# A change to a kernel

A Trainium2 kernel in Tile. Each change is traced through the code before it is run; then its result is given, and at the end why.

## The inputs

From the reference program:

~~~python
D_MODEL = 1024
BATCH = 1
SEQ = 1024
DEPTH = 1
CHUNK = 64
RET_HEADS = 4
RET_QK_DIM = 256
RET_V_DIM = 256
RET_QK = RET_HEADS * RET_QK_DIM
RET_V = RET_HEADS * RET_V_DIM
POOL_WINDOWS = (2, 4, 8, 16)
POOL_GROUPS = 4
POOL_GROUP_DIM = 256
POOL_WIDTH = POOL_GROUPS * POOL_GROUP_DIM
N_BRANCH = 2
IN_WIDTH = 2 * RET_QK + 2 * RET_V + POOL_WIDTH + N_BRANCH * D_MODEL
D_FF = 2816
ROPE_BASE = 10000.0
NORM_EPS = 1e-6
FFN_RES_WEIGHT = 0.5
kernel_name = "hybrid_retention_pool_macaron"
_drawn_inputs = setup_inputs
def setup_inputs(seed: int = 0) -> dict:
    key = jax.random.key(seed)
    ks = jax.random.split(key, 20)
    f32 = jnp.float32
    def nrm(k, shape, fan_in):
        return jax.random.normal(k, shape, f32) * (fan_in ** -0.5)
    def gain(k, shape):
        return 1.0 + 0.02 * jax.random.normal(k, shape, f32)
    return {
        "x": jax.random.normal(ks[0], (BATCH, SEQ, D_MODEL), f32),
        "norm_ffn1": gain(ks[1], (DEPTH, D_MODEL)),
        "ffn1_w_in": nrm(ks[2], (DEPTH, D_MODEL, 2 * D_FF), D_MODEL),
        "ffn1_w_out": nrm(ks[3], (DEPTH, D_FF, D_MODEL), D_FF),
        "norm_mix": gain(ks[4], (DEPTH, D_MODEL)),
        "w_in": nrm(ks[5], (DEPTH, D_MODEL, IN_WIDTH), D_MODEL),
        "gate_bias": 0.02 * jax.random.normal(ks[6], (DEPTH, N_BRANCH, D_MODEL), f32),
        "pool_w": nrm(ks[7], (DEPTH, POOL_GROUPS, POOL_GROUP_DIM, POOL_GROUP_DIM), POOL_GROUP_DIM),
        "pool_scale": gain(ks[8], (DEPTH, POOL_WIDTH)),
        "w_ret_up": nrm(ks[9], (DEPTH, RET_V, D_MODEL), RET_V),
        "w_pool_up": nrm(ks[10], (DEPTH, POOL_WIDTH, D_MODEL), POOL_WIDTH),
        "w_out": nrm(ks[11], (DEPTH, D_MODEL, D_MODEL), D_MODEL),
        "norm_ffn2": gain(ks[12], (DEPTH, D_MODEL)),
        "ffn2_w_in": nrm(ks[13], (DEPTH, D_MODEL, 2 * D_FF), D_MODEL),
        "ffn2_w_out": nrm(ks[14], (DEPTH, D_FF, D_MODEL), D_FF),
        "norm_final": gain(ks[15], (D_MODEL,)),
    }
def setup_inputs(seed=0):
    import zlib
    import numpy as np
    out = dict(_drawn_inputs(seed))
    spreads = {}
    factors = {'norm_ffn1': 5.562,
     'norm_mix': 3.919,
     'gate_bias': 8.0,
     'pool_scale': 20.9,
     'norm_ffn2': 21.38,
     'norm_final': 8.187}
    for name, (base, spread) in spreads.items():
        noise = np.random.default_rng([zlib.crc32(name.encode()), seed]).standard_normal(out[name].shape)
        drawn = base * np.exp(spread * noise) if base else spread * noise
        out[name] = __import__('jax').numpy.asarray(drawn.astype(out[name].dtype))
    for name, factor in factors.items():
        out[name] = (out[name] * factor).astype(out[name].dtype)
    return out
~~~

## The kernel

This version passes the check below.

~~~python
from collections import deque
from contextlib import ExitStack, contextmanager
from itertools import chain
import numpy as np
import concourse.bass as bass
from concourse import mybir
from concourse._compat import with_exitstack
F32 = mybir.dt.float32
F32R = mybir.dt.float32r
AF = mybir.ActivationFunctionType
ALU = mybir.AluOpType
ADD, SUB, MUL = ALU.add, ALU.subtract, ALU.mult
P = 128
S = 1024
D = 1024
KT = D // P
H = S // 2
DFF = 2816
FT = DFF // P
FH = FT // 2
NH = 4
HD = 256
CHUNK = 64
EPS = 1e-6
V_FFN1, V_MIX, V_FFN2, V_FINAL, V_SCALE, V_B0, V_B1 = (i * KT for i in range(7))
NV = 7 * KT
C_ID, C_ONE, C_CNT, C_KDEC, C_QDEC = 0, P, 2 * P, 2 * P + 64, 2 * P + 80
NC = 2 * P + 96
N_MV, N_T4, N_RAW, N_WT, N_TL, N_C2 = 28, 9, 4, 5, 3, 10
LOOK = 4
class Flow:
    def __init__(self):
        self.back, self.rate = deque(), 2
    def run(self, steps):
        ahead = deque()
        for step in chain(steps, [None] * LOOK):
            if step is not None:
                step[0]()
            ahead.append(step)
            if len(ahead) > LOOK:
                done = ahead.popleft()
                if done is not None:
                    done[1]()
                    self.some(self.rate)
    def some(self, n):
        while n and self.back:
            self.back.popleft()()
            n -= 1
    def until(self, ready):
        while not ready():
            self.back.popleft()()
    def add(self, *work):
        self.back.extend(work)
@with_exitstack
def block_kernel(ctx: ExitStack, tc, x, x_tok, vecs, f1_in, f1_out, w_in, pool_w, w_ret, w_pool, w_o,
                 f2_in, f2_out, rope, decay, consts, out):
    nc = tc.nc
    mm = nc.tensor.matmul
    tt = nc.vector.tensor_tensor
    stt = nc.vector.scalar_tensor_tensor
    act = nc.scalar.activation
    copy = nc.scalar.copy
    soon = tc.high_priority
    flow = Flow()
    cp = ctx.enter_context(tc.tile_pool(name="cp", bufs=1))
    sb = ctx.enter_context(tc.tile_pool(name="sb", bufs=1))
    ps = ctx.enter_context(tc.tile_pool(name="ps", bufs=8, space=bass.MemoryType.PSUM))
    dr = ctx.enter_context(tc.tile_pool(name="dr", bufs=1, space=bass.MemoryType.DRAM))
    def mv(name):
        return sb.tile([P, 2, H], F32R, tag="mv", bufs=N_MV, name=name)
    def wt(name):
        return sb.tile([P, 2, 4, P], F32R, tag="wt", bufs=N_WT, name=name)
    def raw(name):
        return sb.tile([P, S], F32, tag="raw", bufs=N_RAW, name=name)
    def tl(name):
        return sb.tile([P, S], F32, tag="tl", bufs=N_TL, name=name)
    def t4(name):
        return sb.tile([P, S], F32, tag="t4", bufs=N_T4, name=name)
    def c2(name):
        return sb.tile([P, H], F32, tag="c2", bufs=N_C2, name=name)
    def bank(name):
        return ps.tile([P, H], F32, tag="ps", name=name)
    def load(dst, src):
        nc.sync.dma_start(dst, src)
    def spill(name, n, width=S):
        return [dr.tile([P, width], F32, tag=f"{name}{i}", name=f"{name}{i}") for i in range(n)]
    def half(t, j):
        return t[:, j * H : (j + 1) * H]
    def flat(w, j, n=4):
        return w[:, j, :n].rearrange("p a b -> p (a b)")
    def split(hi, lo, src):
        copy(hi, src)
        tt(lo, src, hi.bitcast(F32), SUB)
    def split_scaled(hi, lo, src, by):
        act(hi, src, AF.Copy, scale=by)
        stt(lo, src, by, hi.bitcast(F32), MUL, SUB)
    def operand(src, name):
        m = mv(name)
        split(m[:, 0], m[:, 1], src)
        return m
    def weights(src, name):
        w = wt(name)
        n = src.shape[-1] // P
        split(flat(w, 0, n), flat(w, 1, n), src)
        return w
    def mm3(dst, w, m, start, stop):
        mm(dst, w[0], m[0], start=start, stop=False, skip_group_check=True)
        mm(dst, w[0], m[1], start=False, stop=False, skip_group_check=True)
        mm(dst, w[1], m[0], start=False, stop=stop, skip_group_check=True)
    def parts(m, at=slice(None)):
        return m[:, 0, at], m[:, 1, at]
    vec = cp.tile([P, NV], F32, name="vec")
    neg = cp.tile([P, NV], F32, name="neg")
    cst = cp.tile([P, NC], F32, name="cst")
    load(vec, vecs)
    warm = cp.tile([P, 1], F32, name="warm")
    nc.vector.memset(warm, 1.0)
    act(warm, warm, AF.Square)
    nc.vector.tensor_scalar(neg, vec, -1.0, None, MUL)
    ident, ones = cst[:, C_ID : C_ID + P], cst[:, C_ONE : C_ONE + P]
    def inverse_root(sums, n, name):
        m = sums.shape[-1]
        def st(k):
            return sb.tile([P, 8], F32, tag="st", bufs=10, name=f"{name}{k}")[:, :m]
        v, r0, r1, t = st("v"), st("r0"), st("r1"), st("t")
        nc.vector.tensor_scalar(v, sums, 1.0 / n, EPS, MUL, ADD)
        act(r0, v, AF.Sqrt)
        nc.vector.reciprocal(r1, r0)
        tt(t, r1, r1, MUL)
        tt(t, t, v, MUL)
        nc.vector.tensor_scalar(t, t, -0.5, 1.5, MUL, ADD)
        r = sb.tile([P, 8], F32, tag="rt", bufs=3, name=f"{name}r")[:, :m]
        tt(r, r1, t, MUL)
        return r
    def token_sums(ssq, tiles, name):
        sums = bank(f"{name}sum")
        for k, j in enumerate(tiles):
            mm(sums[:, k : k + 1], ssq[:, j * P : (j + 1) * P], ones[:, :1], start=k == 0, stop=True,
               skip_group_check=True)
        return sums[:, : len(tiles)]
    def spread(r, name):
        n = r.shape[-1]
        b = bank(f"{name}b")[:, : n * P]
        dg = c2(f"{name}dg")[:, : n * P]
        for j in range(n):
            nc.vector.tensor_scalar(dg[:, j * P : (j + 1) * P], ident, r[:, j : j + 1], None, MUL)
        mm(b, ones, dg, start=True, stop=True)
        return b
    class Norm:
        def __init__(self, name):
            self.name, self.ssq, self.seen = name, None, set()
        def square(self, mt, tokens, src):
            if self.ssq is None:
                self.ssq = t4(f"{self.name}ssq")
            dst = self.ssq[:, tokens]
            if tokens.start not in self.seen:
                act(dst, src, AF.Square)
                self.seen.update(range(tokens.start, tokens.stop, HD))
            else:
                q = c2(f"{self.name}q{mt}_{tokens.start}")[:, : tokens.stop - tokens.start]
                act(q, src, AF.Square)
                tt(dst, dst, q, ADD)
    class Next(Norm):
        def __init__(self, name, gain, keep=None):
            super().__init__(name)
            self.gain, self.keep = gain, keep
            self.M, self.tiles, self.t1s, self.rb = {}, {}, {}, None
        def quarter(self, mt, tokens, tile):
            src = tile[:, tokens]
            self.tiles[mt, tokens.start // H] = src
            if self.keep is not None:
                load(self.keep[mt][:, tokens], src)
            self.square(mt, tokens, src)
        def put(self, n, i, src, by=None):
            m = mv(f"{self.name}{n}{i}")
            if by is None:
                split(m[:, 0], m[:, 1], src)
            else:
                split_scaled(m[:, 0], m[:, 1], src, by)
            self.M[n, i] = m
        def g(self, mt, v=None):
            v = vec if v is None else v
            return v[:, self.gain + mt : self.gain + mt + 1]
        def r11(self, i):
            self.put("R11", i, self.tiles[i, 0], self.g(i))
        def r12(self, i):
            self.put("R12", i, self.tiles[i, 1], self.g(i))
        def r22(self, i):
            R22 = self.tiles[i + 4, 1]
            act(R22, R22, AF.Copy, scale=self.g(i + 4))
        def t2(self, i):
            R11, R12, R22 = self.tiles[i, 0], self.tiles[i, 1], self.tiles[i + 4, 1]
            t1 = self.t1s[i] = c2(f"{self.name}t1{i}")
            tt(t1, R12, R11, SUB)
            stt(R11, t1, self.g(i, neg), R22, MUL, ADD)
            self.put("T2", i, R11)
        def t1(self, i):
            self.put("T1", i, self.t1s.pop(i), self.g(i))
        def t3(self, i):
            R12, R22 = self.tiles[i, 1], self.tiles[i + 4, 1]
            stt(R12, R12, self.g(i, neg), R22, MUL, ADD)
            self.put("T3", i, R12)
        def r21(self, i):
            self.put("R21", i, self.tiles[i + 4, 0], self.g(i + 4))
        def p22(self, i):
            self.put("R22", i, self.tiles[i + 4, 1])
        def t4_(self, i):
            R21, T2 = self.tiles[i + 4, 0], self.tiles[i, 0]
            stt(R21, R21, self.g(i + 4), T2, MUL, SUB)
            self.put("T4", i, R21)
        def work(self, *steps):
            for f in steps:
                for i in range(4):
                    flow.add(lambda f=f, i=i: f(i))
        def stats(self, sums=None):
            def go():
                r = inverse_root(sums if sums is not None else token_sums(self.ssq, range(8), self.name), D, self.name)
                self.r_tok = r
                rb = t4(f"{self.name}rb")
                for q in range(2):
                    copy(half(rb, q), spread(r[:, 4 * q : 4 * q + 4], f"{self.name}{q}"))
                self.rb = rb
            flow.add(go)
        def operand(self, n, i):
            flow.until(lambda: (n, i) in self.M)
            return self.M[n, i]
        def rms(self):
            flow.until(lambda: self.rb is not None)
            return self.rb
    def strassen(nx, wa, wb, name, evac, end):
        t = {}
        def blocks():
            ra, rb = raw(f"{name}ra"), raw(f"{name}rb")
            load(ra, wa)
            load(rb, wb)
            t.update(L11=half(ra, 0), L12=half(ra, 1), L21=half(rb, 0), L22=half(rb, 1))
        def combine(n, a, b, op):
            t[n] = c2(f"{name}{n}")
            tt(t[n], t[a], t[b], op)
        def prep_w(n):
            def go():
                if n == "L11":
                    blocks()
                elif n == "S2":
                    combine("S1", "L21", "L22", ADD)
                    combine("S2", "S1", "L11", SUB)
                elif n == "S3":
                    combine("S3", "L11", "L21", SUB)
                elif n == "S4":
                    combine("S4", "L12", "S2", SUB)
                t["w", n] = weights(t[n], f"{name}w{n}")
            return go
        def prod(dst, w, m, start, stop):
            for i in range(4):
                mm3(t[dst], parts(t["w", w], i), parts(nx.operand(m, i)), start and i == 0, stop and i == 3)
        def u(n):
            t[n] = c2(f"{name}{n}")
            return t[n]
        def b1():
            t["a"] = bank(f"{name}a")
            prod("a", "L11", "R11", True, False)
            with soon():
                copy(u("p1"), t["a"])
        def b6():
            t["b"] = bank(f"{name}b")
            prod("b", "S2", "T2", True, False)
            with soon():
                tt(u("u2"), t["b"], t["p1"], ADD)
        def b5():
            t["c"] = bank(f"{name}c")
            prod("c", "S1", "T1", True, False)
        def b7():
            prod("b", "S3", "T3", False, False)
            with soon():
                tt(u("u3"), t["b"], t["p1"], ADD)
                evac((1, 1), t["c"], t["u3"])
        def b2():
            prod("a", "L12", "R21", False, True)
            with soon():
                evac((0, 0), t["a"], None)
        def b3():
            prod("c", "S4", "R22", False, True)
            with soon():
                evac((0, 1), t["c"], t["u2"])
        def b4():
            prod("b", "L22", "T4", False, True)
            with soon():
                evac((1, 0), t["b"], t["p1"])
            end()
        return [(prep_w("L11"), b1), (prep_w("S2"), b6), (prep_w("S1"), b5), (prep_w("S3"), b7),
                (prep_w("L12"), b2), (prep_w("S4"), b3), (prep_w("L22"), b4)]
    def in_turn(groups, order=range(7), first=2):
        groups = list(groups)
        steps = [g() for g in groups[:first]]
        for n in order:
            for g in steps:
                yield g[n]
        for g in groups[first:]:
            yield from g()
    def plain(M, nk, src, name, evac):
        t = {}
        for q in range(0, nk, 4):
            def prep(q=q):
                if q == 0:
                    t["raw"] = raw(f"{name}raw")
                    load(t["raw"][:, : nk * P], src)
                t[q] = weights(t["raw"][:, q * P : (q + 4) * P], f"{name}w{q}")
            def body(q=q):
                if q == 0:
                    t["dst"] = [bank(f"{name}d{j}") for j in range(2)]
                for i in range(4):
                    w = parts(t[q], i)
                    m = [parts(M(q + i)[j]) for j in range(2)]
                    first, final = q + i == 0, q + i == nk - 1
                    for j in range(2):
                        mm(t["dst"][j], w[0], m[j][0], start=first, stop=False)
                        mm(t["dst"][j], w[0], m[j][1], start=False, stop=False)
                    for j in range(2):
                        mm(t["dst"][j], w[1], m[j][0], start=False, stop=final)
                if q + 4 == nk:
                    evac(t["dst"])
            yield prep, body
    def ffn_in(nx, w, ops, name, start=None):
        R, T, B, T4 = ops
        hid = {}
        def group(g):
            gate_up = []
            def evac(which, in0, in1):
                if not gate_up:
                    new = tl if start and g == 0 else t4
                    gate_up.extend((new(f"{name}g{g}"), new(f"{name}u{g}")))
                tile, j = which
                dst = half(gate_up[tile], j)
                if in1 is not None:
                    tt(dst, in0, in1, ADD)
                elif nx.rb is not None:
                    tt(dst, in0, half(nx.rb, j), MUL)
                    return
                else:
                    copy(dst, in0)
                flow.add(lambda: tt(dst, dst, half(nx.rms(), j), MUL))
            def end():
                gate, up = gate_up
                def swish():
                    act(gate, gate, AF.Silu)
                def times(j):
                    tt(half(up, j), half(gate, j), half(up, j), MUL)
                flow.add(swish, lambda: times(0), lambda: times(1))
                hid[g] = up
                k = g % FH
                if g < FH:
                    return
                lo, hi, e = hid.pop(k), up, {}
                R11, R12, R21, R22 = half(lo, 0), half(lo, 1), half(hi, 0), half(hi, 1)
                def w1():
                    e["n"], e["m"] = t4(f"{name}n{k}"), c2(f"{name}m{k}")
                    tt(half(e["n"], 0), R12, R11, SUB)
                    tt(half(e["n"], 1), R22, R12, SUB)
                    load(B[k], e["n"])
                def w2():
                    tt(R12, R22, half(e["n"], 0), SUB)
                    load(R[k], lo)
                    load(T[k], hi)
                def w3():
                    tt(e["m"], R21, R12, SUB)
                    load(T4[k], e["m"])
                    done.add(k)
                flow.add(w1, w2, w3)
            if start and g == 0:
                return plain_group(nx, start, f"{name}{g}_", evac, end)
            return lambda: strassen(nx, w[g, 0], w[g, 1], f"{name}{g}_", evac, end)
        done = ops_done[name] = set()
        order = [g for k in range(FH) for g in (k, k + FH)]
        if start:
            return chain(group(0), in_turn((group(g) for g in order[1:]), (0, 4, 1, 2, 3, 5, 6)))
        return in_turn(group(g) for g in order)
    def plain_group(nx, blocks, name, evac, end):
        t, w = {}, {}
        def step(o, i, j):
            def prep():
                if j == 0:
                    w[o, i] = weights(blocks[2 * o + i], f"{name}w{o}{i}")
            def body():
                if i == 0:
                    t[o] = bank(f"{name}{o}{j}")
                for k in range(4):
                    mm3(t[o], parts(w[o, i], k), parts(nx.operand(("R11", "R12", "R21", "R22")[2 * i + j], k)),
                        i == 0 and k == 0, i == 1 and k == 3)
                if i == 1:
                    evac((o, j), t[o], None)
                    if (o, j) == (1, 1):
                        end()
            return prep, body
        return [step(o, i, j) for j in range(2) for i in range(2) for o in range(2)]
    ops_done = {}
    def ffn_out(ops, ready, w, res, name, sink, end, final=False):
        R, T, B, T4 = ops
        t, acc = {}, {}
        S1, S2, S3 = {}, {}, {}
        def kept(store, n, k):
            if k % 2 == 0:
                store[k // 2] = sb.tile([P, S], F32, tag="mv", bufs=N_MV, name=f"{name}{n}{k}")
            return half(store[k // 2], k % 2)
        def both(key, k, src):
            if k % 2 == 0:
                t[key] = (tl if key[0] != "L" else raw)(f"{name}{key}{k}")
                n = min(2, FH - k)
                for z in range(n):
                    load(half(t[key], z), src(k + z))
            return half(t[key], k % 2)
        def p1(k):
            flow.until(lambda: k in ready)
            r = tl(f"{name}r{k}")
            load(r, R[k])
            ra = raw(f"{name}ra{k}")
            load(ra, w[k, :, :S])
            if k == 6:
                for mt in range(KT):
                    acc[mt] = t4(f"{name}acc{mt}")
                    load(acc[mt], res[mt])
            t["x"] = half(ra, 0), half(ra, 1), both("L22a", k, lambda z: w[z, :, 2 * H : 3 * H])
            t["r"] = r
            return half(ra, 0), half(r, 0)
        def p6(k):
            L11, L21, L22 = t["x"]
            s1, s2, s3 = kept(S1, "s1", k), kept(S2, "s2", k), kept(S3, "s3", k)
            tt(s1, L21, L22, ADD)
            tt(s2, s1, L11, SUB)
            tt(s3, L11, L21, SUB)
            return s2, half(t["r"], 1)
        def p2(k):
            r = tl(f"{name}q{k}")
            load(half(r, 0), T[k][:, :H])
            load(half(r, 1), B[k][:, H:])
            t["r"] = r
            L12, s2 = both("L12", k, lambda z: w[z, :, 3 * H :]), half(S2[k // 2], k % 2)
            tt(s2, L12, s2, SUB)
            return L12, half(r, 0)
        def p7(k):
            return half(S3[k // 2], k % 2), half(t["r"], 1)
        def p5(k):
            return half(S1[k // 2], k % 2), both("T1", k, lambda z: B[z][:, :H])
        def p3(k):
            return half(S2[k // 2], k % 2), both("R22", k, lambda z: T[z][:, H:])
        def p4(k):
            return both("L22", k, lambda z: w[z, :, 2 * H : 3 * H]), both("T4", k, lambda z: T4[z])
        bk = {}
        def step(n, f, k, where, start, after):
            o = {}
            def prep():
                L, X = f(k)
                o["w"] = weights(L, f"{name}{n}w{k}")
                o["m"] = operand(X, f"{name}{n}m{k}")
            def body():
                if start and k == 0:
                    for i in range(4):
                        bk[where, i] = bank(f"{name}{n}{where}{i}")
                for i in range(4):
                    mm3(bk[where, i], parts(o["w"], i), parts(o["m"]), start and k == 0, k == FH - 1)
                    if k == FH - 1:
                        after(i)
            return prep, body
        def quarter(mt, j):
            return half(acc[mt], j)
        def onto(mt, j, where, i, last=True):
            q = quarter(mt, j)
            with soon():
                stt(q, bk[where, i], 0.5, q, MUL, ADD)
            if last:
                flow.add(lambda: sink(mt, slice(j * H, (j + 1) * H), acc[mt]))
        def after1(i):
            h = c2(f"{name}p1{i}")
            with soon():
                act(h, bk["a", i], AF.Copy, scale=0.5)
                tt(quarter(i, 1), quarter(i, 1), h, ADD)
            def rest():
                for j in (1, 0):
                    tt(quarter(i + 4, j), quarter(i + 4, j), h, ADD)
            flow.add(rest)
        def after6(i):
            onto(i, 1, "b", i, False)
        def after2(i):
            onto(i, 0, "a", i)
        def after7(i):
            onto(i + 4, 1, "b", i, False)
        def after5(i):
            onto(i + 4, 1, "a", i)
        def after3(i):
            onto(i, 1, "a", i)
            if i == 3:
                end(0)
        def after4(i):
            onto(i + 4, 0, "b", i)
            if i == 3:
                end(1)
        for k in range(FH):
            yield step("p1", p1, k, "a", True, after1)
            yield step("p6", p6, k, "b", True, after6)
        for k in range(FH):
            yield step("p2", p2, k, "a", False, after2)
            yield step("p7", p7, k, "b", False, after7)
        for k in range(FH):
            yield step("p5", p5, k, "a", True, after5)
        for k in range(FH):
            yield step("p3", p3, k, "a", False, after3)
        if not final:
            for k in range(FH):
                yield step("p4", p4, k, "b", False, after4)
            return
        L, X = {}, {}
        def part(i, z):
            tokens = slice(z * HD, (z + 1) * HD)
            q = acc[i + 4][:, tokens]
            with soon():
                stt(q, bk["b", i][:, tokens], 0.5, q, MUL, ADD)
            flow.add(lambda: sink(i + 4, tokens, acc[i + 4]))
            if i == 3:
                end(1 + z)
        def near(k):
            def prep():
                l, r = p4(k)
                L[k], X[k] = (operand(v, f"{name}p4{n}{k}") for v, n in ((l, "w"), (r, "m")))
            def body():
                flow.rate = 1
                for i in range(4):
                    mm3(bk["b", i][:, :HD], parts(L[k], slice(i * P, (i + 1) * P)), parts(X[k], slice(0, HD)), False,
                        k == FH - 1)
                    if k == FH - 1:
                        part(i, 0)
            return prep, body
        def far(i):
            def body():
                flow.rate = 6
                for k in range(FH):
                    mm3(bk["b", i][:, HD:], parts(L[k], slice(i * P, (i + 1) * P)), parts(X[k], slice(HD, H)), False,
                        k == FH - 1)
                part(i, 1)
            return (lambda: None), body
        for k in range(FH):
            yield near(k)
        for i in range(4):
            yield far(i)
    first = Next("n1", V_FFN1)
    xt = {mt: t4(f"x{mt}") for mt in range(KT)}
    ra, rb = raw("ra"), raw("rb")
    lead = half(ra, 0), half(ra, 1), half(rb, 0), half(rb, 1)
    def quarters(j, mts):
        for mt in mts:
            first.tiles[mt, j] = half(xt[mt], j)
            load(first.tiles[mt, j], x[mt, :, j * H : (j + 1) * H])
    load(lead[0], f1_in[0, 0, :, :H])
    quarters(0, range(4))
    load(lead[2], f1_in[0, 1, :, :H])
    load(lead[1], f1_in[0, 0, :, H:])
    quarters(0, range(4, 8))
    load(lead[3], f1_in[0, 1, :, H:])
    quarters(1, range(4))
    quarters(1, range(4, 8))
    load(cst, consts)
    first.work(first.r11, first.r21, first.r12, first.r22, first.p22, first.t2, first.t1, first.t3, first.t4_)
    x_sums = sb.tile([P, 8], F32, tag="ss", bufs=2, name="x_sums")
    def x_square(t):
        r = tl(f"xs{t}")
        load(r, x_tok[t])
        act(r, r, AF.Square, accum_out=x_sums[:, t : t + 1])
    for t in range(8):
        flow.add(lambda t=t: x_square(t))
    first.stats(x_sums)
    ops1 = spill("r", FH), spill("t", FH), spill("b", FH), spill("m", FH, H)
    h1, h2 = spill("h1", KT), spill("h2", KT)
    qs, ks, vs, gs, pooled = (spill(n, KT) for n in ("q", "k", "v", "g", "p"))
    gates = spill("gt", 2 * KT)
    pm, ret = spill("pm", KT), spill("ret", KT)
    def ffn1():
        yield from ffn_in(first, f1_in, ops1, "a", lead)
        yield from ffn_out(ops1, ops_done["a"], f1_out, x, "b", mix.quarter, end1)
    mix = Next("n2", V_MIX, h1)
    def end_of(nx):
        def end(part):
            if part == 0:
                nx.work(nx.r11, nx.r22, nx.t2, nx.t1, nx.t3, nx.p22)
            else:
                nx.work(nx.r21, nx.t4_)
                nx.stats()
        return end
    end1 = end_of(mix)
    tab, stored = {}, set()
    def await_stored(*names):
        flow.until(lambda: stored.issuperset(names))
    def rotary_tables():
        for n, z in (("cos", 0), ("sin", 1)):
            raw_t = tl(f"{n}raw")
            load(raw_t, rope[z])
            tab[n] = t4(n)
            tt(tab[n], raw_t, mix.rms(), MUL)
    def project(kind, n):
        at = {"q": 0, "k": KT, "v": 2 * KT, "g": 3 * KT, "p": 4 * KT, "t": 5 * KT}[kind] + 2 * n
        name = f"{kind}{n}"
        pair = []
        scaled = kind in "gpt"
        def evac(which, in0, in1):
            if not pair:
                pair.extend((t4(f"{name}A"), t4(f"{name}B")))
            tile, j = which
            dst = half(pair[tile], j)
            if in1 is None:
                if scaled:
                    tt(dst, in0, half(mix.rms(), j), MUL)
                else:
                    copy(dst, in0)
                return
            tt(dst, in0, in1, ADD)
            if scaled:
                tt(dst, dst, half(mix.rms(), j), MUL)
        def rotate(j):
            t = {}
            def a():
                if not tab:
                    rotary_tables()
                t["b"], t["c"] = c2(f"{name}b{j}"), c2(f"{name}c{j}")
                t["A"], t["B"] = (half(z, j) for z in pair)
                t["cos"], t["sin"] = half(tab["cos"], j), half(tab["sin"], j)
                tt(t["b"], t["B"], t["sin"], MUL)
                tt(t["c"], t["A"], t["sin"], MUL)
            def b():
                tt(t["A"], t["A"], t["cos"], MUL)
                tt(t["A"], t["A"], t["b"], SUB)
            def c():
                tt(t["B"], t["B"], t["cos"], MUL)
                tt(t["B"], t["B"], t["c"], ADD)
            return a, b, c
        def keep(dst):
            for i, z in enumerate(pair):
                load(dst[2 * n + i], z)
            stored.add(name)
        def swish(i):
            act(pair[i], pair[i], AF.Silu)
            load(gs[2 * n + i], pair[i])
            if i:
                stored.add(name)
        def gate(i):
            z, mt = pair[i], 2 * n + i
            act(z, z, AF.Sigmoid, bias=vec[:, V_B0 + mt : V_B0 + mt + 1])
            load(gates[mt], z)
            if i:
                stored.add(name)
        def window(i):
            win = 2 << n
            t = {}
            def double(step):
                s = t.get("s", pair[i])
                o = t["s"] = t4(f"{name}s{i}_{step}")
                tt(o[:, step:], s[:, step:], s[:, : S - step], ADD)
                copy(o[:, :step], s[:, :step])
            def mean():
                z, s = pair[i], t["s"]
                edge = sb.tile([P, 16], F32, tag="edge", bufs=2, name=f"{name}e{i}")
                tt(edge, s[:, :16], cst[:, C_CNT + 16 * n : C_CNT + 16 * n + 16], MUL)
                tt(edge, edge, z[:, :16], SUB)
                stt(s, s, 1.0 / win, z, MUL, SUB)
                copy(s[:, :16], edge)
                load(pooled[2 * n + i], s)
                if i:
                    stored.add(name)
            return *(lambda b=b: double(1 << b) for b in range(n + 1)), mean
        def end():
            if kind in "qk":
                flow.add(*rotate(0), *rotate(1), lambda: keep(qs if kind == "q" else ks))
                if (kind, n) == heavy[-1]:
                    flow.add(units[0].loads)
            elif kind == "v":
                flow.add(lambda: keep(vs))
            elif kind == "p":
                flow.add(*window(0), *window(1))
            else:
                f = swish if kind == "g" else gate
                flow.add(lambda: f(0), lambda: f(1))
        return lambda: strassen(mix, w_in[at], w_in[at + 1], name, evac, end)
    heavy = [(kind, n) for n in range(4) for kind in "pqk"]
    light = [(kind, n) for kind, m in (("v", 2), ("t", 8), ("g", 4)) for n in range(m)] + [("v", 2), ("v", 3)]
    order = light[:2] + [o for two in zip(heavy, light[2:14]) for o in two] + light[14:]
    def projections():
        for n, step in enumerate(in_turn(project(*o) for o in order)):
            if n == 28:
                flow.rate = 1
            yield step
        flow.rate = 2
    M = {}
    def pool(n):
        Mg, w = {}, []
        def prep():
            await_stored(f"p{n}")
            for i in range(2):
                r = raw(f"pl{n}{i}")
                load(r, pooled[2 * n + i])
                Mg[i] = [operand(half(r, j), f"pl{n}{i}{j}") for j in range(2)]
            r = raw(f"pw{n}")
            load(half(r, 0), pool_w[n])
            w.append(weights(half(r, 0), f"pw{n}"))
        def body():
            for i in range(2):
                mt = 2 * n + i
                dst = [bank(f"px{mt}{j}") for j in range(2)]
                for kt in range(2):
                    for j in range(2):
                        mm3(dst[j], parts(w[0], 2 * kt + i), parts(Mg[kt][j]), kt == 0, kt == 1)
                M[mt] = []
                for j in range(2):
                    m = mv(f"po{mt}{j}")
                    split_scaled(m[:, 0], m[:, 1], dst[j], vec[:, V_SCALE + mt : V_SCALE + mt + 1])
                    M[mt].append(m)
        return prep, body
    def pool_up():
        for mt in range(KT):
            def evac(dst, mt=mt):
                gt = raw(f"pg{mt}")
                await_stored(f"t{(KT + mt) // 2}")
                load(gt, gates[KT + mt])
                for j in range(2):
                    tt(half(gt, j), dst[j], half(gt, j), MUL)
                load(pm[mt], gt)
            yield from plain(M.get, KT, w_pool[mt], f"pu{mt}", evac)
    def fillers():
        for n in range(4):
            yield pool(n)
        yield from pool_up()
    def by_token(get, scale, name):
        slots = []
        for jj in range(2):
            b = bank(f"{name}b{jj}")
            m = mv(f"{name}{jj}")
            for z in range(2):
                for i in range(2):
                    j = 2 * jj + z
                    nc.tensor.transpose(b[:, z * HD + i * P : z * HD + (i + 1) * P], get(i)[:, j * P : (j + 1) * P],
                                        ident)
            for z in range(2):
                sl = slice(z * HD, (z + 1) * HD)
                split_scaled(m[:, 0, sl], m[:, 1, sl], b[:, sl], scale(2 * jj + z))
            slots.append(m)
        return slots
    def col(t, n):
        return t[:, n : n + 1]
    class Unit:
        def __init__(self, h, nh):
            self.h, self.nh, self.name = h, nh, f"{h}{nh}"
        def loads(self):
            await_stored(*(f"{n}{self.h}" for n in "qkv"))
            at = slice(self.nh * H, (self.nh + 1) * H)
            self.src = {}
            for n, spilled in (("v", vs), ("q", qs), ("k", ks)):
                r = self.src[n] = tl(f"{n}{self.name}")
                for i in range(2):
                    load(half(r, i), spilled[2 * self.h + i][:, at])
            if self.nh == 0:
                self.dec = sb.tile([P, H], F32, tag="dec", bufs=1, name=f"dec{self.h}")
                load(self.dec, decay[self.h])
                self.ss = sb.tile([P, 8], F32, tag="ss", bufs=2, name=f"ss{self.h}")
                self.O = {}
        def follow(self, u):
            self.dec, self.ss, self.O, self.state = u.dec, u.ss, u.O, u.state
        def values(self):
            self.V = by_token(lambda i: half(self.src["v"], i), lambda j: col(mix.r_tok, 4 * self.nh + j),
                              f"v{self.name}")
        def keys(self):
            self.kd = by_token(lambda i: half(self.src["k"], i), lambda j: col(cst, C_KDEC + 4 * self.h + j),
                               f"kd{self.h}")
        def operands(self):
            self.Q = [operand(half(self.src["q"], i), f"q{self.name}{i}") for i in range(2)]
            self.K = [operand(half(self.src["k"], i), f"k{self.name}{i}") for i in range(2)]
        def scores(self):
            self.sm = []
            for j in range(4):
                wid = H - j * P
                b = bank(f"s{self.name}{j}")
                for i in range(2):
                    mm3(b[:, :wid], parts(self.K[i], slice(j * P, (j + 1) * P)), parts(self.Q[i], slice(j * P, H)),
                        i == 0, i == 1)
                c = c2(f"sc{self.name}{j}")
                tt(c[:, :wid], b[:, :wid], self.dec[:, :wid], MUL)
                m = sb.tile([P, 2, H], F32R, tag="t4", bufs=N_T4, name=f"sm{self.name}{j}")
                split(m[:, 0, :wid], m[:, 1, :wid], c[:, :wid])
                self.sm.append(m)
        def cell(self, banks, t):
            return banks[t // 2][:, (t % 2) * HD : (t % 2 + 1) * HD]
        def v(self, j, at=None):
            o = (j % 2) * HD
            return parts(self.V[j // 2], slice(o, o + HD))
        def inner(self):
            self.ob = [bank(f"ob{self.name}{z}") for z in range(2)]
            for j in range(4):
                for t in range(j, 4):
                    mm3(self.cell(self.ob, t), parts(self.sm[j], slice((t - j) * P, (t - j + 1) * P)), self.v(j),
                        j == 0 and t % 2 == 0, j == t)
        def across(self):
            if self.nh == 0:
                b = bank(f"st{self.h}")
                for i in range(2):
                    for j in range(4):
                        o = (j % 2) * HD + i * P
                        mm3(b[:, i * HD : (i + 1) * HD], parts(self.kd[j // 2], slice(o, o + P)), self.v(j),
                            i == 0 and j == 0, j == 3)
                self.state = sb.tile([P, 2, H], F32R, tag="t4", bufs=N_T4, name=f"state{self.h}")
                split(self.state[:, 0], self.state[:, 1], b)
            else:
                self.xb = [bank(f"xb{self.h}{z}") for z in range(2)]
                for t in range(4):
                    for i in range(2):
                        mm3(self.cell(self.xb, t), parts(self.Q[i], slice(t * P, (t + 1) * P)),
                            parts(self.state, slice(i * HD, (i + 1) * HD)), i == 0 and t % 2 == 0, i == 1)
        def outputs(self):
            o = self.O[self.nh] = t4(f"o{self.name}")
            tiles = [o[:, t * HD : (t + 1) * HD] for t in range(4)]
            if self.nh == 0:
                for z in range(2):
                    copy(half(o, z), self.ob[z])
            else:
                for t in range(4):
                    act(tiles[t], self.cell(self.xb, t), AF.Copy, scale=col(cst, C_QDEC + 4 * self.h + t))
                for z in range(2):
                    tt(half(o, z), self.ob[z], half(o, z), ADD)
            for t in range(4):
                junk = c2(f"junk{self.name}{t}")
                act(junk[:, :HD], tiles[t], AF.Square, accum_out=col(self.ss, 4 * self.nh + t))
        def normalise(self):
            r = inverse_root(self.ss, HD, f"ir{self.h}")
            for nh in range(2):
                for t in range(4):
                    sl = self.O[nh][:, t * HD : (t + 1) * HD]
                    nc.vector.tensor_scalar(sl, sl, col(r, 4 * nh + t), None, MUL)
        def finish(self):
            for i in range(2):
                await_stored(f"g{self.h}")
                g = tl(f"rg{self.h}{i}")
                load(g, gs[2 * self.h + i])
                for nh in range(2):
                    b = bank(f"ot{self.h}{nh}{i}")
                    for t in range(4):
                        o = t * HD + i * P
                        nc.tensor.transpose(b[:, t * P : (t + 1) * P], self.O[nh][:, o : o + P], ident)
                    tt(half(g, nh), b, half(g, nh), MUL)
                load(ret[2 * self.h + i], g)
    units = [Unit(h, nh) for h in range(NH) for nh in range(2)]
    RET = {}
    def none():
        pass
    def take(kts):
        for kt in kts:
            r = tl(f"ret{kt}")
            load(r, ret[kt])
            RET[kt] = [operand(half(r, j), f"ret{kt}{j}") for j in range(2)]
    def retention():
        filler = fillers()
        def fill(n=1):
            for _ in range(n):
                f = next(filler, None)
                if f is not None:
                    yield f
        yield units[0].operands, units[0].values
        for n, u in enumerate(units):
            after = units[n + 1] if n + 1 < len(units) else None
            def scores(u=u, n=n):
                if u.nh == 1:
                    u.follow(units[n - 1])
                u.scores()
            def rest(u=u, after=after):
                u.inner()
                u.across()
                if after:
                    after.operands()
                u.outputs()
                if u.nh == 1:
                    u.normalise()
            yield none, scores
            if u.nh == 0:
                yield none, u.keys
                if n:
                    yield none, units[n - 1].finish
            yield from fill()
            if after:
                yield after.loads, after.values
            yield none, rest
            yield from fill()
        yield none, lambda: take(range(6))
        yield from fill(2)
        yield none, units[-1].finish
        yield from fill(2)
        yield none, lambda: take((6, 7))
    MG = {}
    def merge():
        for mt in range(KT):
            def evac(dst, mt=mt):
                gt, o = tl(f"rgt{mt}"), tl(f"rpm{mt}")
                load(gt, gates[mt])
                load(o, pm[mt])
                MG[mt] = []
                for j in range(2):
                    tt(half(gt, j), dst[j], half(gt, j), MUL)
                    tt(half(gt, j), half(gt, j), half(o, j), ADD)
                    MG[mt].append(operand(half(gt, j), f"mg{mt}{j}"))
            yield from plain(RET.get, KT, w_ret[mt], f"ru{mt}", evac)
        for mt in (0, 4, 1, 5, 2, 6, 3, 7):
            def evac(dst, mt=mt):
                base, h = tl(f"h1_{mt}"), t4(f"h2_{mt}")
                load(base, h1[mt])
                for j in range(2):
                    tt(half(h, j), dst[j], half(base, j), ADD)
                for j in range(2):
                    flow.add(lambda j=j: ffn2.quarter(mt, slice(j * H, (j + 1) * H), h))
                i = mt - 4
                if i >= 0:
                    flow.add(lambda: ffn2.r11(i), lambda: ffn2.r22(i), lambda: ffn2.t2(i),
                             lambda: ffn2.t1(i))
                if mt == 7:
                    ffn2.work(ffn2.t3)
                    ffn2.stats()
                    ffn2.work(ffn2.r21, ffn2.p22, ffn2.t4_)
            yield from plain(MG.get, KT, w_o[mt], f"wo{mt}", evac)
    ffn2 = Next("n3", V_FFN2, h2)
    ops2 = spill("r2", FH), spill("t2", FH), spill("b2", FH), spill("m2", FH, H)
    class Last(Norm):
        tiles = {}
        def quarter(self, mt, tokens, tile):
            self.tiles[mt] = tile
            self.square(mt, tokens, tile[:, tokens])
        def end(self, part):
            tokens = (slice(H, S), slice(0, HD), slice(HD, H))[part]
            at = {}
            def stats():
                r = inverse_root(token_sums(self.ssq, range(tokens.start // P, tokens.stop // P), f"fin{part}"), D,
                                 f"fin{part}")
                at["b"] = spread(r, f"fin{part}")
            def scale(mt):
                t = self.tiles[mt][:, tokens]
                stt(t, t, vec[:, V_FINAL + mt : V_FINAL + mt + 1], at["b"], MUL, MUL)
                load(out[mt, :, tokens], t)
            flow.add(stats, *(lambda mt=mt: scale(mt) for mt in range(KT)))
    fin = Last("n4")
    flow.run(chain(ffn1(), projections(), retention(), merge(), ffn_in(ffn2, f2_in, ops2, "c"),
                   ffn_out(ops2, ops_done["c"], f2_out, h2, "d", fin.quarter, fin.end, True)))
    flow.some(-1)
def tables():
    f = np.float32
    n = HD // 2
    inv = (f(10000.0) ** (-np.arange(n, dtype=f) / f(n))).astype(f)
    ang = (np.arange(S, dtype=f)[None, :] * inv[:, None]).astype(f)
    rope = np.stack([np.cos(ang), np.sin(ang)]).astype(f)
    m = np.arange(P)[:, None]
    c = np.arange(H)[None, :]
    seen = c // CHUNK >= m // CHUNK
    lg = np.log(1.0 - 2.0 ** (-5.0 - np.arange(NH, dtype=np.float64)))
    decay = np.stack([np.where(seen, np.exp(g * np.abs(c - m)), 0.0) * HD**-0.5 for g in lg]).astype(f)
    consts = np.zeros((P, NC), f)
    consts[:, C_ID : C_ID + P] = np.eye(P)
    consts[:, C_ONE : C_ONE + P] = 1.0
    for w in range(4):
        at = C_CNT + 16 * w
        consts[:, at : at + 16] = 1.0 / np.minimum(np.arange(16) + 1.0, 2.0 * 2**w)
    n = np.arange(P)[:, None] + P * np.arange(4)[None, :]
    for h, g in enumerate(lg):
        consts[:, C_KDEC + 4 * h : C_KDEC + 4 * h + 4] = np.exp(g * (H - 1 - n)) * HD**-0.5
        consts[:, C_QDEC + 4 * h : C_QDEC + 4 * h + 4] = np.exp(g * (n + 1))
    return rope, decay, consts
def lay_out(i):
    def tiles(w):
        k, n = w.shape
        return w.reshape(k // P, P, n // P, P).transpose(2, 1, 0, 3).reshape(n // P, P, k)
    def pairs(w):
        t = tiles(w)
        return np.stack([t[:FT], t[FT:]], axis=1)
    def halves(w):
        t = w.reshape(2, FH, P, 2, H)
        return np.stack([t[0, :, :, 0], t[0, :, :, 1], t[1, :, :, 1], t[1, :, :, 0]], axis=2).reshape(FH, P, 4 * H)
    rope, decay, consts = tables()
    cols = [i["norm_ffn1"], i["norm_mix"], i["norm_ffn2"], i["norm_final"], i["pool_scale"], i["gate_bias"]]
    vecs = np.concatenate([np.asarray(v).reshape(-1, P) for v in cols]).T
    return {
        "x": np.asarray(i["x"]).reshape(S, D).T.reshape(KT, P, S),
        "x_tok": np.asarray(i["x"]).reshape(8, P, D),
        "vecs": vecs,
        "f1_in": pairs(i["ffn1_w_in"][0]),
        "f1_out": halves(i["ffn1_w_out"][0]),
        "w_in": tiles(i["w_in"][0]),
        "pool_w": i["pool_w"][0].reshape(4, 2, P, 2 * P).transpose(0, 2, 1, 3).reshape(4, P, 4 * P),
        "w_ret": tiles(i["w_ret_up"][0]),
        "w_pool": tiles(i["w_pool_up"][0]),
        "w_o": tiles(i["w_out"][0]),
        "f2_in": pairs(i["ffn2_w_in"][0]),
        "f2_out": halves(i["ffn2_w_out"][0]),
        "rope": rope,
        "decay": decay,
        "consts": consts,
    }
def kernel(**inputs):
    import concourse.bacc as bacc
    import concourse.tile as tile
    from concourse.bass_utils import run_bass_kernel_spmd as run
    arrays = {n: np.ascontiguousarray(a) for n, a in lay_out({k: np.asarray(v) for k, v in inputs.items()}).items()}
    nc = bacc.Bacc("TRN2", target_bir_lowering=False, num_devices=1, dynamic_dma_scratch_size=1024)
    args = [nc.dram_tensor(f"in_{n}", a.shape, F32, kind="ExternalInput").ap() for n, a in arrays.items()]
    args.append(nc.dram_tensor("out_0", (KT, P, S), F32, kind="ExternalOutput").ap())
    with tile.TileContext(nc) as tc:
        block_kernel(tc, *args)
    r = run(nc, [{f"in_{n}": a for n, a in arrays.items()}], core_ids=[0])
    return np.ascontiguousarray(r.results[0]["out_0"].reshape(D, S).T).reshape(1, S, D)
~~~

## The check

Each version is built for the chip and then run in the instruction-level simulator with its race detector on. The run must end, and the outputs must be finite and agree with the reference within bounds. A version can fail by a data race, a semaphore race, a deadlock, NaN or inf, wrong values, a read of memory that it has not written, or a refusal by the build. The simulator fills memory that was never written with NaN and refuses most reads of bytes that still belong to an earlier tile. Tile gives a tile its slot at its first write; tiles of one tag take their slots in the order in which the code first writes them, while other ready work may be reordered; a deadlock over slots is found when the kernel is built.

## Change 1, to the kernel above

~~~diff
--- before.py
+++ after.py
@@ -372,7 +372,7 @@
         done = ops_done[name] = set()
         order = [g for k in range(FH) for g in (k, k + FH)]
         if start:
-            return chain(group(0), in_turn((group(g) for g in order[1:]), (0, 4, 1, 2, 3, 5, 6)))
+            return chain(group(0), in_turn((group(g) for g in order[1:]), (0, 1, 2, 3, 4, 5, 6)))
         return in_turn(group(g) for g in order)
     def plain_group(nx, blocks, name, evac, end):
         t, w = {}, {}
~~~

### Trace

1. The diff has one hunk, in `ffn_in`. The order tuple passed to `in_turn` when `start` is set goes from `(0, 4, 1, 2, 3, 5, 6)` to `(0, 1, 2, 3, 4, 5, 6)`. Only ffn1 has `start` (`lead`), and only the first two Strassen groups, g=11 and g=1, are interleaved. Touched by timing: tags `ps`, `wt`, `raw`, `c2`, `t4`, `mv`, and the order in which `flow` items are demanded. No shape or index changes.

2. Step list. Index 0 is L11/b1, 1 S2/b6, 2 S1/b5, 3 S3/b7, 4 L12/b2, 5 S4/b3, 6 L22/b4. After the 8 plain steps (0-7) the order is now b1,b1,b6,b6,b5,b5,b7,b7,b2,b2,b3,b3,b4,b4 (steps 8-21). The old one moved b2 to directly after b1.

3. Does every product still find its inputs? `combine("S1", ...)` and S2 are made at prep index 1, before S1's weights (2) and S4 (5). b1 writes `p1` before b6 reads it. b6 opens bank b and `u2` reads it before b7 adds. b7's `evac((1, 1), t["c"], t["u3"])` needs c holding only S1·T1, and b5 (2) precedes b7 while b3 (5) follows. b2 adds to bank a after `copy(u("p1"), t["a"])`. b4 comes last. The sums are the same as before.

4. PSUM accumulation: could a start flag clear another partial sum? Each of a, b and c is its own 2 KiB tile. The Trainium skill's PSUM page says a first matmul clears its whole bank on the quadrants written, and here no other group shares that bank. Mid-group reads are ordered by Tile, and that page allows synchronised ones.

5. Bank count. The plain group opens four banks, two per j, each closed by `evac((o, j), t[o], None)`. Then come a, a, b, b, c, c: six live where the old order freed a early. `spread` adds two, making eight even if nothing is released, and `bufs=8`. In fact stats is traced after b2 (step 6), when both a banks have been evacuated. Closed.

6. Flow count. Items: r11 1-4, r21 5-8, r12 9-12, r22 13-16, p22 17-20, t2 21-24, t1 25-28, t3 29-32, t4_ 33-36, x_square 37-44, stats 45. Body 0 forces 4, and each body then adds 2. Body 6 demands `R22` and forces 20, reaching 22; body 7 reaches 24. Then b1 26, 28; b6 30, 32; b5 34, 36; b7 38, 40; b2 42, 44; b3 g11 46, which includes stats. T2 (24), T1 (28) and T3 (32) all precede their demands. `until` would pop them in any case.

7. `t4`, nine slots: eight hold `xt`, released only after t4_. The slot is taken at first write. The first evacuation is now b7 of g=11, writing `up`: the ninth tile, free. At b7 of g=1 the tenth needs an xt release, and items 33-36 are already traced. The old order needed that release at its second b2, before t4_ was traced, so the new one is easier. Later come gate, gate and `rb`: five live.

8. Can t4_ itself be stuck? Its `put("T4", i, R21)` takes `mv` tiles 29-32 of `N_MV` 28, so four must go. R12's four are last read at plain bodies 4 and 5, ahead on TensorE and waiting on none of these slots. Closed.

9. `c2`, ten slots. Prep 10: S1, S2 (2). Body 6: two t1 (4). Prep 11: two more (6). Body 7: t1 2 and 3 (8). Prep 12 reads S1 g11 for the last time; body 8 adds p1, 9 at most. Items 25-28 then release the four t1, and prep 13 the other S1. Later S2×2, p1×2, u2×2 plus a passing S3 or u3 stay near 8. Under 10.

10. `wt`: one weight tile per step, prep four ahead, five slots, as before. `raw`: g=11 takes slots 3 and 4, and g=1 reuses `lead`, whose last reads are preps 0-3. The third group loads at step 22, after prep 20 reads g=11's L22. Closed.

11. Does the scaling by `rb` still happen once? At b7 and b2 `nx.rb` is None, so either `tt` or `copy` plus a queued multiply runs. Once rb exists, the `in1 is None` branch multiplies and returns. `end()` runs in b4, and its `swish` is queued after the multiplies. `hid.pop(0)` finds the plain group's `up`, set in step (1,1). `tl` holds gate0 and up0, leaving one slot for the xs tiles to cycle through.

12. No fault was found. The riskiest access is the tenth `t4` first write at b7 of g=1. It is closed by `stt(R21, R21, self.g(i + 4), T2, MUL, SUB)` followed by the T4 put, which releases xt and depends on nothing behind it. The change looks like a scheduling choice only, and a pass is forecast.

Verdict before the run: it passes the check (chance of passing: 94 in 100).

### Result

The version passed the check.

## Why change 1 passed

A near version deadlocked:

~~~text
DeadlockException: Deadlock detected!
Tile a12_ra_428 (needed by I-430, InstDMACopy from kernel.py::84) is waiting for a slot of tag 'raw' of pool 'sb' (bufs=4); all of that tag's slots are held by a11_ra_384, a11_rb_385, a1_ra_406, a1_rb_407.
Tile dec1_9810 (needed by I-9811, InstDMACopy from kernel.py::84) is waiting for a slot of tag 'dec' of pool 'sb' (bufs=1); all of that tag's slots are held by dec0_9316.
If the tiles on a line above must be live at the same time, raise bufs= for their tag or give some of them another tag.
  line 1002, in kernel: with tile.TileContext(nc) as tc:
~~~

From that version to this one:

~~~diff
--- before.py
+++ after.py
@@ -373,5 +373,5 @@
         order = [g for k in range(FH) for g in (k, k + FH)]
         if start:
-            return chain(group(0), in_turn((group(g) for g in order[1:]), (0, 4, 1, 2, 3, 5, 6), 3))
+            return chain(group(0), in_turn((group(g) for g in order[1:]), (0, 1, 2, 3, 4, 5, 6)))
         return in_turn(group(g) for g in order)
     def plain_group(nx, blocks, name, evac, end):
~~~

The easiest place to break is the `raw` tag with `N_RAW` 4, because each interleaved group holds `ra` from `blocks()` until `prep_w("S4")` reads L12, and `rb` until its last reading prep, `prep_w("L22")`. With `first=2`, groups 11 and 1 hold exactly four tiles, group 1 taking the slots of `lead`, last read at plain preps 0 to 3. Group 12 loads at step 22, through `for g in groups[first:]: yield from g()`, after prep 20 has read group 11's L22. That line keeps it right.

The near version passed `3`, so `for g in steps: yield g[n]` ran group 12's `prep_w("L11")` while groups 11 and 1 still had preps to come. The message names the same tiles: `a12_ra_428` waits for `raw`, held by `a11_ra_384`, `a11_rb_385`, `a1_ra_406`, `a1_rb_407`. The cycle is likely closed by `wt`: group 11's later weights come after group 12's L11 weights in code order. The `dec1_9810` line is likely a consequence.

The order tuple differs too, but the passing kernel has `(0, 4, 1, 2, 3, 5, 6)` with two groups, so that order alone is not the fault. That tags are first written in code order comes from the check's statement; that a slot is held until its tile's last read is inferred, and it fits the holders that the message lists.

On a chip. No chip run of this version is shown, and a pass in the simulator leaves that open.

The trace in hindsight. Step 10 decided it: "The third group loads at step 22, after prep 20 reads g=11's L22" is the `raw` fact that the near version's message bears out. Step 10 is false in "one weight tile per step": plain steps 4 to 7 make none, since `if j == 0` limits the eight plain steps to four tiles. The five slots still suffice, as prep 8 takes the fifth and body 4 last reads `w[0, 0]`. The pass settles the `t4`, `mv`, `c2` and bank counts of steps 5 and 7 to 9 for the build. Step 12 ranked `t4` as riskiest, while the near version's run shows a `raw` deadlock. No step rested on left-out lines.

To carry over. When a change alters how many groups `in_turn` interleaves or their step order, count the `raw` tiles held until each group's last reading prep against `N_RAW`, and find which prep first loads the next group.
